# A change to a kernel

A Trainium2 kernel in raw Bass for eight cores. Each change is traced through the code before it is run; then its result is given, and at the end why.

## The inputs

From the reference program:

~~~python
D_MODEL = 4096
BATCH = 4
SEQ = 2048
DEPTH = 1
ATTN_WIDTH = D_MODEL // 2
CONV_WIDTH = D_MODEL - ATTN_WIDTH
MIX_WIDTH = ATTN_WIDTH + CONV_WIDTH
HEAD_DIM = 128
V_HEAD_DIM = 2 * HEAD_DIM
N_DIFF_HEADS = ATTN_WIDTH // V_HEAD_DIM
CONV_GROUP = 128
N_CONV_GROUPS = CONV_WIDTH // CONV_GROUP
CONV_TAPS = 31
ROPE_THETA = 500000.0
ROPE_DIM = HEAD_DIM // 4
D_FF = -(-8 * D_MODEL // (3 * 256)) * 256
Q_BLOCK = 128
Q_COLS = N_DIFF_HEADS * 2 * HEAD_DIM
K_COLS = N_DIFF_HEADS * 2 * HEAD_DIM
V_COLS = N_DIFF_HEADS * V_HEAD_DIM
GLU_COLS = 2 * CONV_WIDTH
N_IN = Q_COLS + K_COLS + V_COLS + GLU_COLS
DEEPNORM_ALPHA = (2 * DEPTH) ** 0.25
DEEPNORM_BETA = (8 * DEPTH) ** -0.25
LN_EPS = 1e-5
MAX_POS_OFFSET = 1024
kernel_name = 'hybrid_diffattn_conformer_deepnorm'
def setup_inputs(seed: int = 0) -> dict:
    key = jax.random.key(seed)
    ks = jax.random.split(key, 24)
    f32 = jnp.float32
    L, D, F = DEPTH, D_MODEL, D_FF
    def nrm(k, shape, scale):
        return jax.random.normal(k, shape, f32) * scale
    x = nrm(ks[0], (BATCH, SEQ, D), 1.0)
    offset = jax.random.randint(ks[1], (BATCH, 1), 0, MAX_POS_OFFSET, dtype=jnp.int32)
    positions = offset + jnp.arange(SEQ, dtype=jnp.int32)[None, :]
    w_in = nrm(ks[2], (L, D, N_IN), D ** -0.5)
    b_glu = nrm(ks[3], (L, GLU_COLS), 0.02)
    conv_w = nrm(ks[4], (L, CONV_TAPS, CONV_WIDTH), CONV_TAPS ** -0.5)
    conv_b = nrm(ks[5], (L, CONV_WIDTH), 0.02)
    conv_ln_g = 1.0 + nrm(ks[6], (L, CONV_WIDTH), 0.02)
    conv_ln_b = nrm(ks[7], (L, CONV_WIDTH), 0.02)
    lam_q1 = nrm(ks[8], (L, HEAD_DIM), 0.1)
    lam_k1 = nrm(ks[9], (L, HEAD_DIM), 0.1)
    lam_q2 = nrm(ks[10], (L, HEAD_DIM), 0.1)
    lam_k2 = nrm(ks[11], (L, HEAD_DIM), 0.1)
    subln_g = 1.0 + nrm(ks[12], (L, V_HEAD_DIM), 0.02)
    w_o = nrm(ks[13], (L, MIX_WIDTH, D), MIX_WIDTH ** -0.5 * DEEPNORM_BETA)
    ln1_g = 1.0 + nrm(ks[14], (L, D), 0.02)
    ln1_b = nrm(ks[15], (L, D), 0.02)
    w_gate = nrm(ks[16], (L, D, F), D ** -0.5)
    w_up = nrm(ks[17], (L, D, F), D ** -0.5)
    w_down = nrm(ks[18], (L, F, D), F ** -0.5 * DEEPNORM_BETA)
    ln2_g = 1.0 + nrm(ks[19], (L, D), 0.02)
    ln2_b = nrm(ks[20], (L, D), 0.02)
    return {'x': x, 'positions': positions, 'w_in': w_in, 'b_glu': b_glu,
            'conv_w': conv_w, 'conv_b': conv_b, 'conv_ln_g': conv_ln_g, 'conv_ln_b': conv_ln_b,
            'lam_q1': lam_q1, 'lam_k1': lam_k1, 'lam_q2': lam_q2, 'lam_k2': lam_k2,
            'subln_g': subln_g, 'w_o': w_o, 'ln1_g': ln1_g, 'ln1_b': ln1_b,
            'w_gate': w_gate, 'w_up': w_up, 'w_down': w_down, 'ln2_g': ln2_g, 'ln2_b': ln2_b}
~~~

## The kernel

This version passes the check below. Parts that the changes do not touch are left out, as marked.

~~~python
import itertools
import math
import numpy as np
import concourse.bass as bass
import concourse.mybir as mybir
from concourse.bass_utils import run_bass_kernel_spmd
F32 = mybir.dt.float32
BF16 = mybir.dt.bfloat16
I32 = mybir.dt.int32
AF = mybir.ActivationFunctionType
ALU = mybir.AluOpType
AX = mybir.AxisListType
D = 4096
S = 2048
B = 4
TA = 1088
TB = S - TA
# ... lines 18 to 20 left out
KS = 4
KL = 14
NS = (NFB - KL) // KS
NP1 = 8
ALPHA = 2.0 ** 0.25
# ... lines 26 to 30 left out
W_K = 16
# ... lines 32 to 56 left out
class Buf:
    __slots__ = ("name", "writer", "readers", "sem", "cnt", "tw", "tr", "we")
    def __init__(self, name):
        self.name = name
        self.writer = None
        self.readers = []
# ... lines 63 to 67 left out
class SemPool:
# ... lines 69 to 74 left out
    def get(self):
        if self.i == len(self.sems):
            self.sems.append(self.nc.alloc_semaphore(name=f"s{self.i}"))
# ... lines 78 to 81 left out
class Prog:
# ... lines 83 to 95 left out
    def buf(self, name, dma=False):
        b = Buf(f"{name}#{self.nid}")
        self.nid += 1
        if dma:
            b.sem = self.sempool.get()
            self.dmabufs.append(b)
        return b
    def _waits(self, eng, toks):
# ... lines 104 to 108 left out
        for t in toks:
            if t is None:
                continue
            key, sem, val, src = t
# ... lines 113 to 118 left out
        for key, (sem, val) in best.items():
            w[key] = val
            out.append((sem, val))
# ... lines 122 to 136 left out
    def ready(self, reads, writes, eng="pe"):
# ... lines 138 to 143 left out
    def _time(self, eng, reads, writes, cost):
        t0 = max(self.clock[eng], self.ready(reads, writes, eng))
# ... lines 146 to 153 left out
    def op(self, eng, fn, reads=(), writes=(), cost=0.2):
        toks = self._deps(reads, writes)
        waits = self._waits(eng, toks)
        self.ecnt[eng] += 1
        tok = ("e_" + eng, self.esem[eng], self.ecnt[eng], eng)
        self.q[eng].append((waits, [fn], (self.esem[eng], 1)))
        self._time(eng, reads, writes, cost)
        self._update(tok, reads, writes)
    def snapshot(self):
        toks = []
        for e in COMPUTE:
            if self.ecnt[e]:
                toks.append(("e_" + e, self.esem[e], self.ecnt[e], "bar"))
        for b in self.dmabufs:
            if b.cnt:
                toks.append(("d_" + b.name, b.sem, b.cnt, "bar"))
        return toks
    def dma(self, queue, fns, reads, writes, owner, nbytes=0, extra=()):
        toks = self._deps(reads, writes) + list(extra)
        waits = self._waits(queue, toks)
        owner.cnt += 16 * len(fns)
        tok = ("d_" + owner.name, owner.sem, owner.cnt, "dma")
        self.q[queue].append((waits, list(fns), (owner.sem, 16)))
        t0 = max(self.clock[queue], self.ready(reads, writes, queue))
        self.clock[queue] = t0 + 0.1 * len(fns)
        if queue == "pool":
            d = max(self.dq.get(queue, 0.0), t0) + nbytes / 315e3
            t1 = d + 2.0
        else:
            d = max(self.dq.get(queue, 0.0), t0) + nbytes / 200e3
            t1 = d + 3.0
        self.dq[queue] = d
        for b in reads:
            b.tr = max(b.tr, t1)
        for b in writes:
            b.tw = t1
            b.tr = 0.0
            b.we = "dma"
        self._update(tok, reads, writes)
# ... lines 193 to 196 left out
    def fence(self, targets, toks=None):
        toks = self.snapshot() if toks is None else toks
        for e in targets:
            self.pending[e] = self.pending[e] + list(toks)
# ... lines 201 to 211 left out
def dvc(n):
    return (150.0 + 1.042 * n) * 1e-3
def acc_(n):
    return (190.0 + 0.834 * n) * 1e-3
class Mem:
# ... lines 217 to 219 left out
        self.cur = base
        self.top = top
    def at(self, name, shape, dt, off):
        n = int(np.prod(shape[1:])) * (2 if dt == BF16 else 4)
        assert off + n <= self.top, (self.tag, name, off, n, self.top)
        return self.nc.alloc_sbuf_tensor_at(self.tag + name, list(shape), dt, offset=off), (off + n + 31) // 32 * 32
    def new(self, name, shape, dt):
        t, self.cur = self.at(name, shape, dt, self.cur)
        return t
def build_variant(nc, P, env, kind):
    tag = "ab"[kind]
    T = TB if kind else TA
    XN = XB0 if kind else TA
    XO = TA - XB0 if kind else 0
    Q0 = TA if kind else 0
    KEYS = S if kind else TA
    G = T // 2
    NCH = 1 if G <= 512 else 2
    CW = G // NCH
    wst, xto, xtp, posb, cst, tmp, yt = (env[k] for k in ("wst", "xto", "xtp", "posb", "cst", "tmp", "yt"))
    kts, qts, vsd, cvd, mts, hsd, rsd, PS = (env[k] for k in ("kts", "qts", "vsd", "cvd", "mts", "hsd", "rsd", "PS"))
    M = Mem(nc, tag, (nc.sbuf_base + 63) // 64 * 64, nc.sbuf_top)
# ... lines 242 to 253 left out
    KR = [CSTb, SETb]
    SLOT0 = M.cur
    SL = [M.at(f"sl{i}", [128, 4096], BF16, SLOT0 + 8192 * i)[0] for i in range(8)]
    SLh = [[P.buf(f"sl{i}{h}", dma=True) for h in range(2)] for i in range(8)]
    XOFF = SLOT0 + 8 * 8192
    XSZ = max(32 * XN * 2, 32 * G * 4)
    ROFF = XOFF + XSZ
# ... lines 261 to 263 left out
    BK = [PS[:, 512 * i:512 * (i + 1)] for i in range(8)]
    BKb = [P.buf(f"bk{i}") for i in range(8)]
    class Ring:
# ... lines 267 to 271 left out
        def next(self):
            r = self.ids[self.i % len(self.ids)]
            self.i += 1
            return r
    ringsl = Ring(range(4))
    ringgl = Ring(range(4, 8))
    def slot_half(s, half, widx, src_half=None):
# ... lines 279 to 284 left out
        for half in range(2):
# ... lines 286 to 293 left out
    NVST = 4
    VST = [m1.new(f"vst{i}", [128, 256], BF16) for i in range(NVST)]
    VSTb = [P.buf(f"vst{i}", dma=True) for i in range(NVST)]
    if kind:
        COSP = m1.new("cosp", [128, 1024], F32)
        SINP = m1.new("sinp", [128, 1024], F32)
        COSPb = P.buf("cossinp")
        p2_start = m1.cur
    COS = m1.new("cos", [128, XN], F32)
    SIN = m1.new("sin", [128, XN], F32)
    COSb = P.buf("cossin")
    if not kind:
        p2_start = m1.cur
# ... lines 307 to 330 left out
    def sop(eng, fn, reads=(), writes=(), cost=1.2):
        P.op(eng, fn, reads=[CSTb, TMPb, SCRb] + list(reads), writes=[SCRb, SETb] + up + list(writes), cost=cost)
# ... lines 333 to 381 left out
    class Job:
# ... lines 383 to 388 left out
        def part(self, k0, k1):
# ... lines 390 to 399 left out
            rd = [XTg[g] for g in range(k0 // 4, (k1 + 3) // 4)]
# ... lines 401 to 440 left out
    def rope(b1, b2, x0, n, CO, SI, cb, dst, dlist, d0, scale):
        y1, y2 = stgi[0] % NSTG, (stgi[0] + 1) % NSTG
        stgi[0] += 2
        p1, p2 = BK[b1][:, 0:n], BK[b2][:, 0:n]
# ... lines 445 to 458 left out
    def qk(wbase, o, dram, dlist, chunks, CO, SI, cb, scale, ring, first=None, part=None):
        dst = dram[o]
# ... lines 461 to 553 left out
    for half in range(2):
# ... lines 555 to 557 left out
        for _ in range(4):
# ... lines 559 to 568 left out
        if sum(2 for _ in js) >= 8:
            break
    for _ in kmajor([j for q in js for j in q[2:]]):
# ... lines 572 to 576 left out
        for _ in glu(g, gs[g], pre_done[g]):
            pump()
    ringp1 = Ring(range(4, 8))
# ... lines 580 to 599 left out
        for _ in ogen:
# ... lines 601 to 607 left out
        for _ in glu(g):
            pump()
    ringp1.ids = [0, 1, 5, 6, 7] if kind else [0, 1]
# ... lines 611 to 636 left out
    gview = lambda ap: ap.rearrange("p (c w) -> p c w", c=NCH)
    glslots = [SLh[i][h] for i in range(4, 8) for h in range(2)]
    def conv_ln():
        SB = [[2, 3], [6, 7]] if NCH == 2 else [[2], [4]]
        QB = [4, 5] if NCH == 2 else [3]
        def load(gi, g):
            P.dma("sp", [lambda e: e.dma_start(out=CV[:, g, :], in_=cvd[g, :, gi * G:(gi + 1) * G])], reads=[CVD[g]],
                  writes=[CVb[g]] + (glslots if gi == 0 else []), owner=CVb[g], nbytes=256 * G)
        def stats(gi, g):
            x = g % 2
            sb = SB[gi]
            yield ("until", P.ready([CVb[g]], [SQb[x]], "act"))
            P.op("act", lambda e: e.activation(out=SQ[x][:, :], in_=CV[:, g, :], func=AF.Square), reads=[CVb[g]], writes=[SQb[x]], cost=acc_(G))
            def fn(e):
                for c in range(NCH):
                    e.matmul(BK[sb[c]][:, 0:CW], lhsT=ONESC[:, :], rhs=CV[:, g, c * CW:(c + 1) * CW], start=(g == 0), stop=(g == 15))
                for c in range(NCH):
                    ins = e.matmul(BK[QB[c]][:, 0:CW], lhsT=ONESC[:, :], rhs=SQ[x][:, c * CW:(c + 1) * CW], start=(g == 0), stop=(g == 15))
                return ins
            rd, wr = [CVb[g], SQb[x]] + KR, [BKb[b] for b in sb + QB]
            yield rd, wr, lambda: P.op("pe", fn, reads=rd, writes=wr, cost=2 * mmc(G))
        def var(gi):
            sb = SB[gi]
            for c in range(NCH):
                cs = slice(c * CW, (c + 1) * CW)
                P.op("act", lambda e, c=c, cs=cs: e.activation(out=VAR[:, cs], in_=BK[sb[c]][:, 0:CW], func=AF.Square), reads=[BKb[sb[c]]], writes=[VARb], cost=acc_(CW))
                P.op("dve", lambda e, c=c, cs=cs: e.tensor_tensor(out=VAR[:, cs], in0=BK[QB[c]][:, 0:CW], in1=VAR[:, cs], op=ALU.subtract),
                     reads=[BKb[QB[c]], VARb], writes=[VARb], cost=dvc(CW))
            P.op("act", lambda e: e.activation(out=VAR[:, :], in_=VAR[:, :], func=AF.Sqrt, bias=EPSC[:, 0:1], scale=1.0), reads=[VARb] + KR, writes=[VARb], cost=acc_(G) + 1.4)
            P.op("dve", lambda e: e.reciprocal(out=VAR[:, :], in_=VAR[:, :]), reads=[VARb], writes=[VARb], cost=6.5e-3 * G)
        def norm(gi, g):
            x = g % 2
            sb = SB[gi]
            mean = PS[:, 512 * sb[0]:512 * (sb[-1] + 1)].rearrange("p (c w) -> p c w", c=NCH)[:, :, 0:CW]
            P.op("dve", lambda e: e.tensor_tensor(out=gview(YT[x][:, :]), in0=gview(CV[:, g, :]), in1=mean, op=ALU.subtract),
                 reads=[CVb[g]] + [BKb[b] for b in sb], writes=[YTb[x]], cost=dvc(G))
            P.op("dve", lambda e: e.tensor_tensor(out=YT[x][:, :], in0=YT[x][:, :], in1=VAR[:, :], op=ALU.mult),
                 reads=[YTb[x], VARb], writes=[YTb[x]], cost=dvc(G))
            P.op("act", lambda e: e.activation(out=MS[x][:, :], in_=YT[x][:, :], func=AF.Silu,
                                               scale=CST[:, C_CLNG + g:C_CLNG + g + 1], bias=CST[:, C_CLNB + g:C_CLNB + g + 1]),
                 reads=[YTb[x]] + KR, writes=[MSb[x]], cost=acc_(G) + 0.2)
            P.dma("sp", [lambda e: e.dma_start(out=mts[16 + g, :, gi * G:(gi + 1) * G], in_=MS[x][:, :])], reads=[MSb[x]], writes=[MTC[gi][g]], owner=MSb[x], nbytes=256 * G)
        ahead = 3
        for g in range(16 + ahead):
            if g < 16:
                while not conv_end[g]:
                    yield ("conv",)
                yield ("until", conv_end[g])
                load(0, g)
            if g >= ahead:
                yield from stats(0, g - ahead)
        yield None
        var(0)
        for g in range(16 + ahead):
            if g < 16:
                yield None
                norm(0, g)
                load(1, g)
            if g >= ahead:
                yield from stats(1, g - ahead)
        yield None
        var(1)
# ... lines 699 to 704 stand in the diff
        qe = min((q // 128 + 1) * 128, Q0 + T)
        qtiles.append((q, qe - q))
# ... lines 707 to 719 stand in the diff
    p3 = Mem(nc, tag + "p3", SLOT0 + 4 * 8192, SLOT0 + 8 * 8192)
    ER = [[p3.new(f"er{i}{m}", [128, 512], F32) for m in range(2)] for i in range(NEP)]
    PR_ = [p3.new(f"pr{i}", [128, 512], BF16) for i in range(NP_)]
# ... lines 723 to 728 stand in the diff
    PTb = [P.buf("pt") for _ in range(2)]
    SMn = ("nmx", "sum", "w", "lam", "f", "ss", "rs", "rr")
    SMb = [{n: P.buf(n) for n in SMn} for _ in range(4)]
    MTA = [P.buf(f"mta{h}") for h in range(8)]
    eri, pri, pti = [0], [0], [0]
    SPAIR = [2, 4]
    BT, BO = 6, 7
    loaded = set()
    held = [None, None]
    att_fence = [None]
    def head_load(h):
        if h in loaded or h > 7:
            return
        loaded.add(h)
# ... lines 743 to 745 left out
        def gather(dst, dram, n):
            fns = []
            for m in range(2):
                c = 2 * h + m
                o, j = c // 8, c % 8
                for r0, r1, s0 in ((0, 16, 16 * j), (16, 32, 128 + 16 * j), (32, 128, 256 + 96 * j)):
                    fns.append(lambda e, m=m, o=o, r0=r0, r1=r1, s0=s0: e.dma_start(out=dst[r0:r1, m, 0:n], in_=dram[o, s0:s0 + r1 - r0, 0:n]))
            return fns
        o = h // 4
        P.dma("sp", gather(QTH[x], qts, T), reads=QD[o], writes=[QTHb[x]], owner=QTHb[x], nbytes=512 * T, extra=ex)
        P.dma("sp", gather(KTH[x], kts, KEYS), reads=KD[o], writes=[KTHb[x]], owner=KTHb[x], nbytes=512 * KEYS, extra=ex)
        nf = KEYS // 128
        fns = [lambda e, i=i: e.dma_start(out=VH[x][:, i:i + 8, :], in_=vsd[h, 128 * i:128 * (i + 8), :].rearrange("(t p) c -> p t c", p=128))
               for i in range(0, nf, 8)]
        if KEYS % 128:
            fns.append(lambda e: e.dma_start(out=VH[x][0:KEYS % 128, nf, :], in_=vsd[h, 128 * nf:KEYS, :]))
        P.dma("sp", fns, reads=VD[h], writes=[VHb[x]], owner=VHb[x], nbytes=512 * KEYS, extra=ex)
    class Step:
        def __init__(self, h, i, idx):
            self.h, self.x = h, h % 2
            self.qs, self.nq = qtiles[i]
            self.q0 = self.qs - Q0
# ... lines 768 to 777 left out
        def qk(self, ci, p):
# ... lines 779 to 781 left out
            rd, wr = [QTHb[x], KTHb[x]] + KR, [BKb[bk], BKb[bk + 1]]
            def emit():
                diag = c0 <= self.dk0 < c0 + w
                for m in range(2):
                    def fn(e, m=m):
                        ins = e.matmul(BK[bk + m][0:nq, 0:w], lhsT=QTH[x][:, m, self.q0:self.q0 + nq], rhs=KTH[x][:, m, c0:c0 + w],
                                       start=True, stop=not diag)
                        if diag:
                            dw = self.kend - self.dk0
                            off = self.qs - self.dk0
                            ins = e.matmul(BK[bk + m][0:nq, self.dk0 - c0:self.kend - c0], lhsT=IDENT[:, off:off + nq], rhs=MASK[:, 0:dw],
                                           start=False, stop=True)
                        return ins
                    P.op("pe", fn, reads=rd, writes=[BKb[bk + m]], cost=mmc(w) + (0.08 if diag else 0))
# ... lines 796 to 814 left out
        def factors(self):
# ... lines 816 to 818 left out
            mm = sm[0:nq, 32:34]
# ... lines 820 to 851 left out
        def tr(self, ci):
# ... lines 853 to 856 left out
            rd, wr = [PRb[pr]] + KR, [BKb[BT]]
            def emit():
                def fn(e):
                    for j in range(nj):
                        kw = min(128, w - 128 * j)
                        ins = e.matmul(BK[BT][0:kw, j * 128:j * 128 + nq], lhsT=PR_[pr][0:nq, j * 128:j * 128 + kw], rhs=IDENT[0:nq, 0:nq],
                                       start=True, stop=True)
                    return ins
                P.op("pe", fn, reads=rd, writes=wr, cost=nj * 0.081)
            return rd, wr, emit
        def trout(self, ci):
# ... lines 868 to 874 left out
            src = BK[BT][0:kw, 0:nj * 128].rearrange("p (j q) -> p j q", j=nj)[:, :, 0:nq]
            P.op("act", lambda e: e.activation(out=PT[pt][0:kw, 0:nj, 0:nq], in_=src, func=AF.Copy),
                 reads=[BKb[BT]], writes=[PTb[pt]], cost=acc_(nj * nq))
        def pv(self, ci):
            x, nq = self.x, self.nq
            c0, w = self.chunks[ci]
            assert held[x] == self.h
# ... lines 882 to 884 left out
            rd, wr = [PTb[pt], VHb[x]], [BKb[BO]]
            def emit():
                def fn(e):
                    for j in range(nj):
                        kw = min(128, w - 128 * j)
                        ins = e.matmul(BK[BO][0:nq, 0:256], lhsT=PT[pt][0:kw, j, 0:nq], rhs=VH[x][0:kw, c0 // 128 + j, :],
                                       start=(ci == 0 and j == 0), stop=(lastc and j == nj - 1))
                    return ins
                P.op("pe", fn, reads=rd, writes=wr, cost=nj * mmc(256))
            return rd, wr, emit
        def post_a(self):
            nq, sm, sb, y = self.nq, self.sm, self.sb, self.y
            P.op("act", lambda e: e.activation(out=OC[y][0:nq, :], in_=BK[BO][0:nq, 0:256], func=AF.Copy),
                 reads=[BKb[BO]], writes=[OCb[y]], cost=acc_(256))
        def post_b(self):
            nq, sm, sb, y = self.nq, self.sm, self.sb, self.y
            P.op("act", lambda e: e.activation(out=ON[y][0:nq, :], in_=OC[y][0:nq, :], func=AF.Square, accum_out=sm[0:nq, 36:37]),
                 reads=[OCb[y]], writes=[ONb[y], sb["ss"]], cost=acc_(256) + 0.2)
# ... lines 903 to 908 left out
        def post_d(self):
            nq, sm, sb, y = self.nq, self.sm, self.sb, self.y
            P.op("dve", lambda e: e.scalar_tensor_tensor(out=ON[y][0:nq, :], in0=OC[y][0:nq, :], scalar=sm[0:nq, 38:39], in1=G8[0:nq, :],
                                                         op0=ALU.mult, op1=ALU.mult),
                 reads=[OCb[y], sb["rr"]] + KR, writes=[ONb[y]], cost=dvc(256) + 0.06)
        def ot(self):
            nq, y = self.nq, self.y
            rd, wr = [ONb[y]] + KR, [BKb[BT]]
            def emit():
                def fn(e):
                    for c in range(2):
                        ins = e.matmul(BK[BT][:, c * 128:c * 128 + nq], lhsT=ON[y][0:nq, c * 128:(c + 1) * 128], rhs=IDENT[0:nq, 0:nq],
                                       start=True, stop=True)
                    return ins
                P.op("pe", fn, reads=rd, writes=wr, cost=0.162)
# ... lines 924 to 936 stand in the diff
        work = []
        idx = 0
        for h in range(8):
            for i in range(len(qtiles)):
                st = Step(h, i, idx)
                idx += 1
                work += [(st, ci) for ci in range(len(st.chunks))]
# ... lines 944 to 949 stand in the diff
            p, er = slot % 2, slot % NEP
            if cur:
                if ci == 0 and st.q0 == 0:
                    if not has(st.h):
                        yield ("need", st.h)
                    head_load(st.h)
# ... lines 956 to 961 stand in the diff
                yield t.ot()
                t.otout()
            fa, facs = facs, None
            if fa:
                for f in fa[1][0]:
                    f()
            if cur:
                st.mx(ci, p)
            tq, trq = trq, []
            for t, c in tq:
                yield t.tr(c)
            if fa:
                for f in fa[1][1]:
                    f()
            nq_, norm = norm, []
            for t, stage in nq_:
                (t.post_a, t.post_b, t.post_c)[stage]()
                if stage < 2:
                    norm.append((t, stage + 1))
                else:
                    t.post_d()
                    otq.append(t)
            for t, c in pvq:
                yield t.pv(c)
                if c == len(t.chunks) - 1:
                    norm.append((t, 0))
            pvq = []
            if cur:
                st.exp(ci, p, er)
            for t, c in tq:
                t.trout(c)
                pvq.append((t, c))
            n = 0
            while comb and (n == 0 or len(comb) > 4):
                t, c = comb.pop(0)
                t.combine(c)
                trq.append((t, c))
                n += 1
                if n == 1 and len(comb) <= 4:
                    break
            if fa:
                for f in fa[1][2]:
                    f()
                comb += [(fa[0], c) for c in range(len(fa[0].chunks))]
# ... lines 1006 to 1060 stand in the diff
            self.bufs = [BKb[b] for b in banks]
            self.ap = PS[:, 512 * banks[0]:512 * (banks[-1] + 1)].rearrange("p (c w) -> p c w", c=NCH)[:, :, 0:CW]
        def mm(self, c):
            return BK[self.banks[c]][:, 0:CW]
    class Units:
        def __init__(self, groups):
            self.u = [Unit(g) for g in groups]
            self.i = 0
            self.pin = set()
        def next(self):
            while True:
                k = self.i % len(self.u)
                self.i += 1
                if k not in self.pin:
# ... lines 1075 to 1081 stand in the diff
        if nxt[0] is None:
            for r in fl[0]:
                nxt[0] = r
                break
            else:
                nxt[0] = False
        return nxt[0]
    def fill_step():
        if not fill_peek():
            return False
        nxt[0] = None
        fill_peek()
        return True
    def weave(gen):
        for ms in gen:
            if ms is None:
# ... lines 1098 to 1107 left out
            if ms[0] == "until":
                while P.clock["pe"] < ms[1] and fill_step():
                    pass
# ... lines 1111 to 1115 left out
            rd, wr, emit = ms
            while True:
                pe = P.clock["pe"]
                ra = P.ready(rd, wr)
# ... lines 1120 to 1127 left out
    if kind:
        while fill_step():
            pass
        ringp1.ids = list(range(8))
        for _ in vpanel(7, own_v, ringp1, kmaj=True):
            pass
        first = [load_slot(W_K + i) for i in range(4)]
        for _ in load_x(xtp, 1024):
            pass
        for _ in qk(W_K, 0, kts, KD[0], prev_k, COSP, SINP, COSPb, 1.0, ringp1, first):
            pass
        done.add(("pk", 0))
        ringp1.ids = [0, 1]
# ... lines 1141 to 1143 left out
    P.fence(("act", "dve"), att_fence[0])
    weave(attention())
    while fill_step():
        pass
    ringsl.ids = list(range(5))
    snap3 = P.snapshot()
    S0 = SLOT0 + 5 * 8192
    GB = (G * 4 + 31) // 32 * 32
    f0 = S0
    XRES, AST, SQC = [None] * 2, [None] * 2, [None] * 2
    for i in range(2):
        XRES[i], f0 = M.at(f"xres{i}", [128, G], F32, f0)
        AST[i], f0 = M.at(f"ast{i}", [128, G], F32, f0)
    SUMV, f0 = M.at("sumv", [128, G], F32, f0)
    SQV, f0 = M.at("sqv", [128, G], F32, f0)
    LTMP, f0 = M.at("ltmp", [128, G], F32, f0)
    HRB = KS * T * 2
    HR0 = SLOT0 + 4 * 8192
    RS0 = HR0 + 2 * HRB
    E0 = RS0 + 2 * T * 4
    assert f0 <= E0
    HID = [None] * 2
    for i in range(2):
        SQC[i], E0 = M.at(f"sqc{i}", [128, G], F32, E0)
        HID[i], E0 = M.at(f"hid{i}", [128, G], BF16, E0)
    assert E0 <= SLOT0 + 8 * 8192
    XRESb = [P.buf("xres", dma=True) for _ in range(2)]
    ASTb = [P.buf("ast", dma=True) for _ in range(2)]
    SQCb = [P.buf("sqc") for _ in range(2)]
    HIDb = [P.buf("hid", dma=True) for _ in range(2)]
    SUMVb, SQVb, LSTb = P.buf("sumv"), P.buf("sqv"), P.buf("lst")
    P.fence(("act", "dve", "sp", "pool"), snap3)
    UN = Units([[i] for i in range(8)] if NCH == 1 else [[2 * i, 2 * i + 1] for i in range(4)])
    GV = lambda t: gview(t[:, :])
    ln = dict(SUMV=SUMV, SQV=SQV, LTMP=LTMP, SQC=SQC, SUMVb=SUMVb, SQVb=SQVb, LSTb=LSTb, SQCb=SQCb)
    def ln_accum(dc, A, Ab):
        x = dc % 2
        SU, SV, SC = ln["SUMV"], ln["SQV"], ln["SQC"]
        SUb, SVb, SCb = ln["SUMVb"], ln["SQVb"], ln["SQCb"]
        if dc == 0:
            P.op("dve", lambda e: e.tensor_copy(out=SU[:, :], in_=A), reads=[Ab], writes=[SUb], cost=dvc(G / 2))
            P.op("act", lambda e: e.activation(out=SV[:, :], in_=A, func=AF.Square), reads=[Ab], writes=[SVb], cost=acc_(G))
        else:
            P.op("dve", lambda e: e.tensor_tensor(out=SU[:, :], in0=SU[:, :], in1=A, op=ALU.add), reads=[Ab, SUb], writes=[SUb], cost=dvc(G))
            P.op("act", lambda e: e.activation(out=SC[x][:, :], in_=A, func=AF.Square), reads=[Ab], writes=[SCb[x]], cost=acc_(G))
            P.op("dve", lambda e: e.tensor_tensor(out=SV[:, :], in0=SV[:, :], in1=SC[x][:, :], op=ALU.add), reads=[SCb[x], SVb], writes=[SVb], cost=dvc(G))
    def ln_mm(u, src, rd):
        def fn(e):
            for c in range(NCH):
                ins = e.matmul(u.mm(c), lhsT=ONESF[:, :], rhs=src[:, c * CW:(c + 1) * CW], start=True, stop=True)
            return ins
        P.op("pe", fn, reads=rd + KR, writes=u.bufs, cost=4 * mmc(G))
    def ln_stats():
        us, uq = UN.next(), UN.next()
        LT, LTb = ln["LTMP"], ln["LSTb"]
        ln_mm(us, ln["SUMV"], [ln["SUMVb"]])
        ln_mm(uq, ln["SQV"], [ln["SQVb"]])
        P.op("act", lambda e: e.activation(out=GV(LT), in_=us.ap, func=AF.Square), reads=us.bufs, writes=[LTb], cost=acc_(G))
        P.op("dve", lambda e: e.tensor_tensor(out=GV(LT), in0=uq.ap, in1=GV(LT), op=ALU.subtract), reads=uq.bufs + [LTb], writes=[LTb], cost=dvc(G))
        P.op("act", lambda e: e.activation(out=LT[:, :], in_=LT[:, :], func=AF.Sqrt, bias=EPSC[:, 0:1], scale=1.0), reads=[LTb] + KR, writes=[LTb], cost=acc_(G) + 1.4)
        P.op("dve", lambda e: e.reciprocal(out=uq.ap, in_=GV(LT)), reads=[LTb], writes=uq.bufs, cost=6.5e-3 * G)
        UN.pin = {UN.u.index(us), UN.u.index(uq)}
        return us, uq
    def ln_norm(A, Ab, us, uq):
# ... lines 1208 to 1214 stand in the diff
        ln_norm(A, ACCb[dc], us, uq)
        P.op("act", lambda e: e.activation(out=HB[gi][:, dc, :], in_=A, func=AF.Identity, scale=CST[:, C_LN1G + dc:C_LN1G + dc + 1],
                                           bias=CST[:, C_LN1B + dc:C_LN1B + dc + 1]), reads=[ACCb[dc]] + KR, writes=[HBb[gi][dc]], cost=acc_(G) + 0.2)
        P.op("act", lambda e: e.activation(out=AST[x][:, :], in_=A, func=AF.Identity, scale=AG1[:, dc:dc + 1], bias=AB1[:, dc:dc + 1]),
             reads=[ACCb[dc]] + KR, writes=[ASTb[x]], cost=acc_(G) + 0.2)
        P.dma("act", [lambda e: e.dma_start(out=rsd[dc, :, gi * G:(gi + 1) * G], in_=AST[x][:, :])], reads=[ASTb[x]], writes=[RSD[gi][dc]], owner=ASTb[x], nbytes=512 * G)
    def xres_load(dc, gi):
        x = dc % 2
        t0 = XO + gi * G
        P.dma("sp", [lambda e: e.dma_start(out=XRES[x][:, :], in_=xres_src[:, dc, t0:t0 + G])], reads=[], writes=[XRESb[x]], owner=XRESb[x], nbytes=512 * G)
    def wo_chunk(dc, gi):
        s = load_slot(W_O + dc)
        x = dc % 2
        if dc == 0:
            xres_load(0, gi)
        if dc < 31:
            xres_load(dc + 1, gi)
        u = UN.next()
        def fn(e):
            for kc in range(32):
                for c in range(NCH):
                    ins = e.matmul(u.mm(c), lhsT=SL[s][:, kc * 128:(kc + 1) * 128], rhs=HB[gi][:, mpos(kc), c * CW:(c + 1) * CW], start=(kc == 0), stop=(kc == 31))
            return ins
        P.op("pe", fn, reads=HBb[gi] + SLh[s], writes=u.bufs, cost=32 * NCH * mmc(CW))
        P.op("dve", lambda e: e.scalar_tensor_tensor(out=gview(ACC[:, dc, :]), in0=GV(XRES[x]), scalar=ALPHA, in1=u.ap, op0=ALU.mult, op1=ALU.add),
             reads=[XRESb[x]] + u.bufs, writes=[ACCb[dc]], cost=dvc(G))
        ln_accum(dc, ACC[:, dc, :], ACCb[dc])
    HSD = [[P.buf("hsd") for _ in range(NFB)] for _ in range(2)]
    hidi = [0]
    def GU(fb, groups):
        sg_, su = load_slot(W_GT + fb), load_slot(W_UP + fb)
        for gi in groups:
            ug, uu = UN.next(), UN.next()
            x = hidi[0] % 2
            hidi[0] += 1
            for s, u in ((sg_, ug), (su, uu)):
                for c in range(NCH):
                    def fn(e, s=s, u=u, c=c, gi=gi):
                        for kc in range(32):
                            ins = e.matmul(u.mm(c), lhsT=SL[s][:, kc * 128:(kc + 1) * 128], rhs=HB[gi][:, kc, c * CW:(c + 1) * CW], start=(kc == 0), stop=(kc == 31))
                        return ins
                    P.op("pe", fn, reads=HBb[gi] + SLh[s], writes=u.bufs, cost=32 * mmc(CW))
            P.op("act", lambda e, x=x, ug=ug: e.activation(out=GV(SQC[x]), in_=ug.ap, func=AF.Silu), reads=ug.bufs, writes=[SQCb[x]], cost=acc_(G))
            P.op("dve", lambda e, x=x, uu=uu: e.tensor_tensor(out=GV(HID[x]), in0=GV(SQC[x]), in1=uu.ap, op=ALU.mult),
# ... lines 1259 to 1273 stand in the diff
    us, uq = ln_stats()
    for k in range(NP1 - 1):
        for dc in range(32 * k // (NP1 - 1), 32 * (k + 1) // (NP1 - 1)):
            ln1_chunk(dc, us, uq, 1)
        GU(k + 1, [0])
    UN.pin = set()
    for fb in range(NP1):
        GU(fb, [1])
    NB = 2 * NCH
    YA, _ = M.at("ya", [128, 32, T], F32, XOFF)
    YAb = [P.buf(f"ya{i}") for i in range(32)]
    HR = [M.at(f"hr{i}", [128, KS, T], BF16, HR0 + HRB * i)[0] for i in range(2)]
    HRb = [P.buf(f"hr{i}", dma=True) for i in range(2)]
    YD = [P.buf(f"yd{q}", dma=True) for q in range(4)]
    bview = lambda ap: ap.rearrange("p (c w) -> p c w", c=NB)
    lnold = SLh[4] + XRESb + ASTb + [SUMVb, SQVb, LSTb]
    wide = [list(range(i, i + NB)) for i in range(0, 8, NB)]
    wi = [0]
    def hid_load(sp):
        P.dma("sp", [lambda e, fi=fi: e.dma_start(out=HR[sp % 2][:, fi, :], in_=hsd[KS * sp + fi, :, :][:, 0:T]) for fi in range(KS)],
              reads=[HSD[gi][KS * sp + fi] for gi in range(2) for fi in range(KS)], writes=[HRb[sp % 2]] + (lnold if sp < 2 else []), owner=HRb[sp % 2],
              nbytes=KS * 256 * T)
    def res_load(q):
        d0 = 8 * q
        old = ACCb if q < 2 else HBb[0] + HBb[1]
        P.dma("sp", [lambda e: e.dma_start(out=YA[:, d0:d0 + 8, :], in_=rsd[d0:d0 + 8, :, 0:T].rearrange("c p t -> p c t"))],
              reads=[RSD[gi][dc] for gi in range(2) for dc in range(d0, d0 + 8)], writes=YAb[d0:d0 + 8] + old, owner=YD[q], nbytes=8 * 512 * T)
# ... lines 1301 to 1309 left out
    order = [(sp, q) for h in range(2) for sp in range(2) for q in range(2 * h, 2 * h + 2)] + [(sp, q) for sp in range(2, NS) for q in range(4)]
    for sp, q in order:
        for _ in range(1):
            s = load_slot(W_DW + 4 * sp + q)
            for dcl in range(8):
                dc = 8 * q + dcl
                banks = wide[wi[0] % len(wide)]
                wi[0] += 1
                def fn(e, banks=banks, s=s, dcl=dcl, sp=sp):
                    for c in range(NB):
                        for fi in range(KS):
                            ins = e.matmul(BK[banks[c]][:, 0:CW], lhsT=SL[s][:, (dcl * KS + fi) * 128:(dcl * KS + fi + 1) * 128],
                                           rhs=HR[sp % 2][:, fi, c * CW:(c + 1) * CW], start=(fi == 0), stop=(fi == KS - 1))
                    return ins
                P.op("pe", fn, reads=[HRb[sp % 2], SLh[s][dcl // 4]], writes=[BKb[b] for b in banks], cost=KS * NB * mmc(CW))
                src = PS[:, 512 * banks[0]:512 * (banks[-1] + 1)].rearrange("p (c w) -> p c w", c=NB)[:, :, 0:CW]
                y = bview(YA[:, dc, :])
                P.op("dve", lambda e, src=src, y=y: e.tensor_tensor(out=y, in0=y, in1=src, op=ALU.add),
                     reads=[YAb[dc]] + [BKb[b] for b in banks], writes=[YAb[dc]], cost=dvc(T))
        if q == 3 and sp + 2 < NS:
            hid_load(sp + 2)
    HF0 = [RS0, HR0]
    HF = [M.at(f"hf{i}", [128, KL, G], BF16, HF0[i])[0] for i in range(2)]
    assert HF0[0] + KL * G * 2 <= SLOT0 + 8 * 8192 and KL * G * 2 <= 2 * HRB
    HFb = [P.buf(f"hf{i}", dma=True) for i in range(2)]
    WP = [M.at(f"wp{i}", [128, KL * 128], BF16, SLOT0 + 4096 * i)[0] for i in range(4)]
    WPb = [P.buf(f"wp{i}", dma=True) for i in range(4)]
    e0 = SLOT0 + 2 * 8192
    T2 = {}
    for n in ("s", "v", "l", "c0", "c1", "o0", "o1"):
        T2[n], e0 = M.at("t2" + n, [128, G], F32, e0)
# ... lines 1341 to 1345 left out
    ln.update(SUMV=T2["s"], SQV=T2["v"], LTMP=T2["l"], SQC=[T2["c0"], T2["c1"]], SUMVb=P.buf("s2"), SQVb=P.buf("v2"), LSTb=P.buf("l2"),
              SQCb=[P.buf("c2") for _ in range(2)])
    for gi in range(2):
        k0 = KS * NS
# ... lines 1350 to 1355 left out
        dc, x = n % 32, n % 4
# ... lines 1357 to 1369 left out
        gi, dc, x = n // 32, n % 32, n % 4
# ... lines 1371 to 1388 left out
    for dc in range(32):
        ln2_chunk(dc, us, uq, 1)
    P.barrier()
def build_program():
    nc = bass.Bass("TRN2", target_bir_lowering=False)
    dr = lambda n, s, dt, kind: nc.dram_tensor(n, s, dt, kind=kind).ap()
    env = dict(
        wst=dr("wst", [NSLOT * 128, 4096], F32, "ExternalInput"),
        xto=dr("xto", [D, TA], F32, "ExternalInput"),
# ... lines 1398 to 1401 left out
        kind=dr("kind", [1, 16], I32, "ExternalInput"),
# ... lines 1403 to 1408 left out
        rsd=dr("rsd", [32, 128, TA], F32, "Internal"),
        mts=dr("mts", [32, 128, TA], BF16, "Internal"),
        PS=nc.alloc_psum_tensor("ps", [128, 4096], F32),
# ... lines 1412 to 1414 left out
    for kind in range(2):
        pool.rewind()
        P = Prog(nc, pool)
# ... lines 1418 to 1465 left out
    for dc in range(32):
# ... lines 1467 to 1470 left out
    for sp in range(NS):
# ... lines 1472 to 1479 left out
def prep_inputs(inp):
# ... lines 1481 to 1500 left out
    for b in range(B):
        posb = np.ascontiguousarray(np.broadcast_to(pos[b][None, :], (128, S)))
        for kind in range(2):
            xto = np.zeros((D, TA), dtype=np.float32)
# ... lines 1505 to 1522 left out
~~~

## The check

Each version is built for the chip and then run in the instruction-level simulator with its race detector on. The run must end, and the outputs must be finite and agree with the reference within bounds. A version can fail by a data race, a semaphore race, a deadlock, NaN or inf, wrong values, a read of memory that it has not written, or a refusal by the build. The simulator fills memory that was never written with NaN and refuses most reads of bytes that still belong to an earlier tile.

## Change 1, to the kernel above

~~~diff
--- before.py
+++ after.py
@@ -699,6 +699,16 @@
         for g in range(16):
             yield None
             norm(1, g)
+    HB = [M.at(f"hb{i}", [128, 32, G], BF16, ROFF + 64 * G * i)[0] for i in range(2)]
+    ACC, _ = M.at("acc", [128, 32, G], F32, XOFF)
+    HBb = [[P.buf(f"hb{i}{k}") for k in range(32)] for i in range(2)]
+    MHd = [P.buf("mhd", dma=True) for _ in range(3)]
+    ACCb = [P.buf(f"acc{i}") for i in range(32)]
+    NXP = 3 if kind else 2
+    XRESPb = [P.buf("xresp", dma=True) for _ in range(NXP)]
+    RSD = [[P.buf("rsd") for _ in range(32)] for _ in range(2)]
+    mpos = lambda kc: (kc - 16) % 32
+    xres_src = xto.rearrange("(c p) t -> p c t", p=128)
     qtiles = []
     q = Q0
     while q < Q0 + T:
@@ -707,13 +717,19 @@
         q = qe
     NKT = -(-KEYS // 128)
     p2 = Mem(nc, tag + "p2", p2_start, nc.sbuf_top)
-    QTH = [p2.new(f"qth{i}", [128, 2, T], BF16) for i in range(2)]
-    KTH = [p2.new(f"kth{i}", [128, 2, KEYS], BF16) for i in range(2)]
-    VH = [p2.new(f"vh{i}", [128, NKT, 256], BF16) for i in range(2)]
-    MST = [p2.new(f"mst{i}", [128, 2, T], BF16) for i in range(2)]
+    QTH, KTH, VH, MST = [], [], [], []
+    for i in range(2):
+        QTH.append(p2.new(f"qth{i}", [128, 2, T], BF16))
+        KTH.append(p2.new(f"kth{i}", [128, 2, KEYS], BF16))
+        VH.append(p2.new(f"vh{i}", [128, NKT, 256], BF16))
+        MST.append(p2.new(f"mst{i}", [128, 2, T], BF16))
+    assert p2.cur - p2_start >= 0 and ROFF + 64 * G <= p2_start + 4 * T + 4 * KEYS + 512 * NKT + 4 * T
     ON = [p2.new(f"on{i}", [128, 256], BF16) for i in range(2)]
     SMALL = [p2.new(f"small{i}", [128, 40], F32) for i in range(4)]
     XRESP = [p2.new(f"xresp{i}", [128, G], F32) for i in range(2)]
+    if kind:
+        assert p2_start - ROFF >= 36 * G
+        XRESP.append(M.at("xresp2", [128, G], F32, ROFF + 32 * G)[0])
     NEP, NP_ = 7, 3
     PT = [p2.new(f"pt{i}", [128, 4, 128], BF16) for i in range(2)]
     OC = [None, p2.new("oc1", [128, 256], F32)]
@@ -723,6 +739,7 @@
     OC[0] = p3.new("oc0", [128, 256], F32)
     OCb = [P.buf(f"oc{i}") for i in range(2)]
     QTHb, KTHb, VHb, MSTb = ([P.buf(n, dma=True) for _ in range(2)] for n in ("qth", "kth", "vh", "mst"))
+    set0 = [QTHb[0], KTHb[0], VHb[0], MSTb[0]]
     ONb = [P.buf("on") for _ in range(2)]
     ERb = [[P.buf("er") for _ in range(2)] for _ in range(NEP)]
     PRb = [P.buf("pr") for _ in range(NP_)]
@@ -924,13 +941,23 @@
             return rd, wr, emit
         def otout(self):
             nq, y, z = self.nq, self.y, self.h % 2
-            src = BK[BT][:, 0:256].rearrange("p (c q) -> p c q", c=2)[:, :, 0:nq]
-            P.op("act", lambda e: e.activation(out=MST[z][:, :, self.q0:self.q0 + nq], in_=src, func=AF.Copy),
-                 reads=[BKb[BT]], writes=[MSTb[z]], cost=acc_(256))
+            view = BK[BT][:, 0:256].rearrange("p (c q) -> p c q", c=2)
+            n0 = min(max(G - self.q0, 0), nq) if self.h == 7 else 0
+            if n0:
+                k0 = mpos(14)
+                P.op("act", lambda e: e.activation(out=HB[0][:, k0:k0 + 2, self.q0:self.q0 + n0], in_=view[:, :, 0:n0], func=AF.Copy),
+                     reads=[BKb[BT]], writes=HBb[0][k0:k0 + 2] + set0, cost=acc_(2 * n0))
+            if n0 < nq:
+                P.op("act", lambda e: e.activation(out=MST[z][:, :, self.q0 + n0:self.q0 + nq], in_=view[:, :, n0:nq], func=AF.Copy),
+                     reads=[BKb[BT]], writes=[MSTb[z]], cost=acc_(2 * (nq - n0)))
             if self.last:
                 h = self.h
-                P.dma("sp", [lambda e: e.dma_start(out=mts[2 * h:2 * h + 2, :, 0:T].rearrange("c d t -> d c t"), in_=MST[z][:, :, :])],
+                t0 = G if h == 7 else 0
+                P.dma("sp", [lambda e: e.dma_start(out=mts[2 * h:2 * h + 2, :, t0:T].rearrange("c d t -> d c t"), in_=MST[z][:, :, t0:T])],
                       reads=[MSTb[z]], writes=[MTA[h]], owner=MSTb[z], nbytes=512 * T)
+    def mix_early():
+        P.dma("sp", [lambda e, q=q: e.dma_start(out=HB[0][:, mpos(q):mpos(q) + 7, :], in_=mts[q:q + 7, :, 0:G].rearrange("c p t -> p c t")) for q in (0, 7)],
+              reads=MTA[0:7], writes=[HBb[0][mpos(k)] for k in range(14)] + set0 + VSTb + [COSPb if kind else COSb], owner=MHd[0], nbytes=14 * 256 * G)
     need = {h: [("pk", h // 4), ("pv", h)] if kind else [("k", h // 4), ("v", h), ("q", h // 4)] for h in range(8)}
     has = lambda h: all(n in done for n in need.get(h, []))
     def attention():
@@ -944,6 +971,7 @@
         comb, trq, pvq, norm, otq = [], [], [], [], []
         facs = None
         slot = since = 0
+        early = [False]
         while slot < len(work) or comb or trq or pvq or norm or otq or facs:
             cur = work[slot] if slot < len(work) else None
             st, ci = cur if cur else (None, None)
@@ -956,6 +984,9 @@
                 since = since + 1 if st.q0 or ci else 0
                 if since >= 8 and st.h < 7 and has(st.h + 1):
                     head_load(st.h + 1)
+                if st.h == 7 and since >= 8 and MTA[6].writer is not None and not early[0]:
+                    early[0] = True
+                    mix_early()
                 yield st.qk(ci, p)
             oq, otq = otq, []
             for t in oq:
@@ -1006,55 +1037,62 @@
             if cur and ci == len(st.chunks) - 1:
                 facs = (st, st.factors())
             slot += 1
-    HB = [M.at(f"hb{i}", [128, 32, G], BF16, ROFF + 64 * G * i)[0] for i in range(2)]
-    ACC, _ = M.at("acc", [128, 32, G], F32, XOFF)
-    HBb = [[P.buf(f"hb{i}{k}") for k in range(32)] for i in range(2)]
-    MHd = [P.buf("mhd", dma=True) for _ in range(2)]
-    ACCb = [P.buf(f"acc{i}") for i in range(32)]
-    XRESPb = [P.buf("xresp", dma=True) for _ in range(2)]
-    mpos = lambda kc: (kc - 16) % 32
-    xres_src = xto.rearrange("(c p) t -> p c t", p=128)
-    def mix_load(half, gi, over=()):
+    def mix_load(half, gi, over=(), place=None):
         tsl = slice(gi * G, (gi + 1) * G)
         k0 = 16 * half
+        hb = gi if place is None else place
         rd = MTC[gi] if half else MTA
-        P.dma("sp", [lambda e, q=q: e.dma_start(out=HB[gi][:, mpos(k0 + 4 * q):mpos(k0 + 4 * q) + 4, :], in_=mts[k0 + 4 * q:k0 + 4 * q + 4, :, tsl].rearrange("c p t -> p c t"))
-                     for q in range(4)], reads=rd, writes=[HBb[gi][mpos(k)] for k in range(k0, k0 + 16)] + list(over), owner=MHd[gi], nbytes=16 * 256 * G)
-    def wo_half(gi, half, units, XR, XRb, first):
-        tsl = slice(gi * G, (gi + 1) * G)
+        P.dma("sp", [lambda e, q=q: e.dma_start(out=HB[hb][:, mpos(k0 + 4 * q):mpos(k0 + 4 * q) + 4, :], in_=mts[k0 + 4 * q:k0 + 4 * q + 4, :, tsl].rearrange("c p t -> p c t"))
+                     for q in range(4)], reads=rd, writes=[HBb[hb][mpos(k)] for k in range(k0, k0 + 16)] + list(over), owner=MHd[1 + hb], nbytes=16 * 256 * G)
+    def wo_half(gi, half, units, XR, XRb, mode):
         k0 = 16 * half
+        hb = gi if mode == "second" else 0
         s = None
         for dc in range(32):
             if dc % 2 == 0:
                 s = ringsl.next()
             hh = dc % 2
+            x = dc % len(XR)
             slot_half(s, hh, W_O + dc, half)
-            if first:
-                x = dc % 2
-                P.dma("sp", [lambda e, x=x, dc=dc: e.dma_start(out=XR[x][:, :], in_=xres_src[:, dc, XO + tsl.start:XO + tsl.stop])], reads=[], writes=[XRb[x]], owner=XRb[x],
-                      nbytes=512 * G)
-            banks = [units.next() for _ in range(NCH)] if first else None
-            u = None if first else units.next()
+            if mode != "second":
+                for d in (range(len(XR)) if dc == 0 else (dc + len(XR) - 1,) if dc + len(XR) <= 32 else ()):
+                    y, t0 = d % len(XR), XO + gi * G
+                    P.dma("sp", [lambda e, y=y, d=d, t0=t0: e.dma_start(out=XR[y][:, :], in_=xres_src[:, d, t0:t0 + G])], reads=[], writes=[XRb[y]], owner=XRb[y], nbytes=512 * G)
+            elif gi:
+                if dc == 0:
+                    part_load(0)
+                if dc < 31:
+                    part_load(dc + 1)
+            woven = mode != "second"
+            banks = [units.next() for _ in range(NCH)] if woven else None
+            u = None if woven else units.next()
             for c in range(NCH):
-                out, ob = (BK[banks[c]][:, 0:CW], [BKb[banks[c]]]) if first else (u.mm(c), u.bufs)
+                out, ob = (BK[banks[c]][:, 0:CW], [BKb[banks[c]]]) if woven else (u.mm(c), u.bufs)
                 for k1 in range(0, 16, 4):
-                    rd = [SLh[s][hh]] + [HBb[gi][mpos(k0 + k)] for k in range(k1, k1 + 4)]
+                    rd = [SLh[s][hh]] + [HBb[hb][mpos(k0 + k)] for k in range(k1, k1 + 4)]
                     yield rd, ob
                     def fn(e, out=out, s=s, hh=hh, k1=k1, c=c):
                         for k in range(k1, k1 + 4):
                             ins = e.matmul(out, lhsT=SL[s][:, hh * 2048 + k * 128:hh * 2048 + (k + 1) * 128],
-                                           rhs=HB[gi][:, mpos(k0 + k), c * CW:(c + 1) * CW], start=(k == 0), stop=(k == 15))
+                                           rhs=HB[hb][:, mpos(k0 + k), c * CW:(c + 1) * CW], start=(k == 0), stop=(k == 15))
                         return ins
                     P.op("pe", fn, reads=rd, writes=ob, cost=4 * mmc(CW))
-                if first:
+                if woven:
                     cs = slice(c * CW, (c + 1) * CW)
-                    P.op("dve", lambda e, x=x, cs=cs, out=out, dc=dc: e.scalar_tensor_tensor(out=ACC[:, dc, cs], in0=XR[x][:, cs], scalar=ALPHA, in1=out,
-                                                                                      op0=ALU.mult, op1=ALU.add),
-                         reads=[XRb[x]] + ob, writes=[ACCb[dc]], cost=dvc(CW))
-            if not first:
+                    dst, db = (ACC[:, dc, cs], ACCb[dc]) if mode == "first" else (XR[x][:, cs], XRb[x])
+                    P.op("dve", lambda e, x=x, cs=cs, out=out, dst=dst: e.scalar_tensor_tensor(out=dst, in0=XR[x][:, cs], scalar=ALPHA, in1=out,
+                                                                                              op0=ALU.mult, op1=ALU.add),
+                         reads=[XRb[x]] + ob, writes=[db], cost=dvc(CW))
+            if mode == "memory":
+                P.dma("sp", [lambda e, x=x, dc=dc: e.dma_start(out=rsd[dc, :, G:2 * G], in_=XR[x][:, :])], reads=[XRb[x]], writes=[RSD[1][dc]], owner=XRb[x], nbytes=512 * G)
+            if mode == "second":
                 a = gview(ACC[:, dc, :])
-                P.op("dve", lambda e, a=a, u=u: e.tensor_tensor(out=a, in0=a, in1=u.ap, op=ALU.add), reads=[ACCb[dc]] + u.bufs, writes=[ACCb[dc]], cost=dvc(G))
+                i0, ib = (gview(XR[x][:, :]), [XRb[x]]) if gi else (a, [ACCb[dc]])
+                P.op("dve", lambda e, a=a, u=u, i0=i0: e.tensor_tensor(out=a, in0=i0, in1=u.ap, op=ALU.add), reads=ib + u.bufs, writes=[ACCb[dc]], cost=dvc(G))
                 ln_accum(dc, ACC[:, dc, :], ACCb[dc])
+    def part_load(dc):
+        x = dc % 2
+        P.dma("sp", [lambda e: e.dma_start(out=XRES[x][:, :], in_=rsd[dc, :, G:2 * G])], reads=[RSD[1][dc]], writes=[XRESb[x]], owner=XRESb[x], nbytes=512 * G)
     class Unit:
         def __init__(self, banks):
             self.banks = banks
@@ -1075,7 +1113,10 @@
                     return self.u[k]
     def wo_pre():
         mix_load(1, 0, RTb + STGb + VSTb + [COSPb if kind else COSb])
-        yield from wo_half(0, 1, ringp1, XRESP, XRESPb, True)
+        yield from wo_half(0, 1, ringp1, XRESP, XRESPb, "first")
+        if kind:
+            mix_load(1, 1, place=0)
+            yield from wo_half(1, 1, ringp1, XRESP, XRESPb, "memory")
     fl = [itertools.chain(ogen, () if kind else wo_pre())]
     nxt = [None]
     def fill_peek():
@@ -1208,7 +1249,6 @@
         a = gview(A)
         P.op("dve", lambda e: e.tensor_tensor(out=a, in0=a, in1=us.ap, op=ALU.subtract), reads=[Ab] + us.bufs, writes=[Ab], cost=dvc(G))
         P.op("dve", lambda e: e.tensor_tensor(out=a, in0=a, in1=uq.ap, op=ALU.mult), reads=[Ab] + uq.bufs, writes=[Ab], cost=dvc(G))
-    RSD = [[P.buf("rsd") for _ in range(32)] for _ in range(2)]
     def ln1_chunk(dc, us, uq, gi):
         x = dc % 2
         A = ACC[:, dc, :]
@@ -1259,15 +1299,23 @@
                  reads=[SQCb[x]] + uu.bufs, writes=[HIDb[x]], cost=dvc(G))
             P.dma("sp", [lambda e, x=x, gi=gi: e.dma_start(out=hsd[fb, :, gi * G:(gi + 1) * G], in_=HID[x][:, :])], reads=[HIDb[x]], writes=[HSD[gi][fb]], owner=HIDb[x],
                   nbytes=256 * G)
-    mix_load(0, 0)
-    mix_load(1, 1)
+    if not kind:
+        mix_load(1, 1)
     mix_load(0, 1)
-    for _ in wo_half(0, 0, UN, XRES, XRESb, False):
+    for _ in wo_half(0, 0, UN, XRES, XRESb, "second"):
         pass
     us, uq = ln_stats()
+    second = wo_half(1, 0, UN, XRES, XRESb, "second") if kind else None
     for dc in range(32):
         ln1_chunk(dc, us, uq, 0)
-        wo_chunk(dc, 1)
+        if kind:
+            for _ in range(4 * NCH):
+                next(second)
+        else:
+            wo_chunk(dc, 1)
+    if kind:
+        for _ in second:
+            pass
     UN.pin = set()
     ringsl.ids = list(range(4))
     GU(0, [0])
~~~

### Trace

1. The diff, hunk by hunk.
 - HB, ACC, HBb, MHd (now three), ACCb, XRESPb (three for `kind` 1) and RSD are created before attention.
 - QTH/KTH/VH/MST are allocated one set at a time. A third XRESP tile goes at `ROFF + 32 * G` for `kind` 1, with two asserts.
 - `set0` lists the four buffers of set 0.
 - `otout` of head 7 sends columns below G straight to HB[0]. Its store covers only G:T.
 - `mix_early` loads mts chunks 0..13 into HB[0] on sp, during head 7.
 - `attention` gains the `early` flag and the call.
 - `mix_load` takes `place`. `wo_half` has modes first, memory and second. `part_load` reads partial sums from rsd.
 - `wo_pre` of `kind` 1 adds a "memory" pass for group 1. The old RSD line goes.
 - The tail drops `mix_load(0, 0)` and, for `kind` 1, interleaves `second` with `ln1_chunk`.

2. Sizes. For `kind` 0, T = 1088 and G = 544, so NCH = 2 and CW = 272. For `kind` 1, T = 960 and G = 480, so NCH = 1. One HB position is 2G bytes. HB[0] spans ROFF to ROFF+64G. `mpos(0)` = 16, `mpos(13)` = 29, `mpos(14)` = 30 and `mpos(16)` = 0.

3. Head 7 output: do the columns split correctly? For `kind` 0 the tile with q0 = 512 has nq = 128, so n0 = 32: HB gets columns 512..543 and MST the rest. For `kind` 1 the first tile is 1088..1152 (64 rows), then 128 each. At q0 = 448, n0 = 32, which ends at 480 = G. Later tiles have n0 = 0. The store reads MST[1] at G:T only, all written by head 7. ScalarE reads PSUM and writes bf16 to SBUF, which is legal. The split closes.

4. Does head 7's direct write hit live data of head 6? Positions 30 and 31 end at ROFF+64G, and the assert places that within set 0 or below it. The op lists `set0` in writes, so it waits for the readers of QTH[0], KTH[0], VH[0] and for the MST[0] store. Steps are processed in order, so head 6's `pv` and `otout` are already recorded. Closed by `writes=HBb[0][k0:k0 + 2] + set0`.

5. Is `mix_early` always called? For `kind` 0, nine tiles up to 1088 keys, assuming 512-wide chunks, give 1+1+1+1+2+2+2+2+3 = 15 slots in head 7. Head 6's last step ends in slot L. Factors run at L+1, combines at L+2..L+4, the last `tr` at L+5, `pv` at L+6, post a, b, c at L+7..L+9 and `otout` at L+10. The check comes before `otout`, so the call falls at L+11, head 7 index 10, with since = 10. That is before 14. `kind` 1 has about 28 slots. The chunk construction is left out, but the printed pipeline leaves room.

6. Does `mix_early` read complete data? `reads=MTA[0:7]` covers chunks 0..13, two per head. Head 7 supplies chunks 14 and 15 directly. Its two starts write positions 16..22 and 23..29. The source closes.

7. What lies under `mix_early`'s destination in `kind` 1? Positions 16..29 are ROFF+32G to ROFF+60G, bytes 15360 to 28800 past ROFF. `XRESP.append(M.at("xresp2", [128, G], F32, ROFF + 32 * G)[0])` occupies 4G bytes, 15360 to 17280: exactly positions 16 and 17, that is attention chunks 0 and 1. Only the assert `p2_start - ROFF >= 36 * G` guards it, and that keeps it off the set tiles, not off HB[0].

8. Is XRESP[2] tied to those positions by a buffer? Its accesses name only `XRESPb[2]`. The writes of `mix_early` are HBb[0][16..29], `set0`, VSTb and COSPb. XRESPb[2] is absent. The filler in turn never names HBb[0][16] or [17] for its XR loads. So neither direction has a dependency.

9. Could another wait order them? Run the "memory" pass with len(XR) = 3. At dc = 0, d = 0, 1, 2 are loaded. At dc = 14, d = 16 goes to slot 1. At dc = 27, d = 29 goes to slot 2, and waits for the store of dc = 26. At dc = 29, d = 31 goes to slot 1. The store of dc = 29 reads XR[2] and raises XRESPb[2]'s semaphore. No later load goes to slot 2, since dc + 3 <= 32 stops at d = 31. The next printed wait on that value is `snap3`, after attention and the remaining filler.

10. Both DMAs are issued from sp. Does that order them? The Trainium skill's DMA page says that completion is not FIFO per issuing engine, that nothing orders DMAs across the 16 engines, and that the semaphore is the ordering available. Hence the write of positions 16 and 17 is not ordered after the store's read, even if the filler ended long before.

11. If the filler has not ended by `mix_early`, the case is worse. A later `e.dma_start(out=XR[y][:, :]` for y = 2, and the DVE op in "memory" mode writing XR[2], go over chunks 0 and 1 already loaded. `weave(attention())` lets filler run at any slot, and `while fill_step(): pass` runs the rest after attention. The lines that install the filler for `kind` 1 (1141 to 1143) are left out, but `if kind:` inside `wo_pre` and its "memory" pass exist for it. `second` needs the resulting RSD data.

12. Is the first load of XRESP[2] ordered after the phase 1 tiles there? `mix_load(1, 0, RTb + STGb + VSTb + ...)` is issued on sp before it, and its waits stall sp before the later load. This side closes, for the buffers named there.

13. HB[0] reuse: `mix_load(1, 1, place=0)` writes HBb[0][0..15] and waits for the PE reads of the "first" pass. "memory" reads with hb = 0. After attention, "second" for group 0 reads positions 16..31 of HB[0], and for group 1 those of HB[1], loaded by `mix_load(0, 1)`. The indices agree.

14. Interleaving: with NCH = 1, `second` has 4 yields per dc. The DVE write of ACC[0] runs on the fifth `next`, after `ln1_chunk(1)`. The reads of ACC[0] by `ln1_chunk(0)` are tracked by ACCb[0]. `part_load` reads RSD[1][dc] after the store that wrote it, and `ln1_chunk(..., 1)` overwrites rsd later through the same buffer. The pinned units are skipped by `UN.next`. This closes.

15. `kind` 0 keeps two XRESP tiles beyond set 1. Its HB[0] positions 16 and 17 have no such alias. Whether RT or STG reach past ROFF+32G cannot be formed, because those allocations are left out.

16. Weighing: the one fault with printed evidence is the alias of XRESP[2] and HB[0] positions 16 and 17 in `kind` 1. On every schedule the last slot 2 store and `mix_early` lack a shared buffer or wait. On schedules with late filler, loads and DVE writes collide too, and chunks 0 and 1 would also be wrong. A race report is met before any comparison of outputs. The remaining doubt is a wait in an unseen line, or filler that is never installed as `wo_pre`. A data race is forecast.

Verdict before the run: it fails with a data race (chance of passing: 20 in 100).

### Result

The version failed with a data race.

~~~text
RaceCondition: Single-core race (core 0)
WRITE(bhb0_228) without proper synchronization with prior op WRITE(bxresp2_247) which is DVE instruction #1853, but this WRITE is only synchronized with DVE instructions through #1847. The current op is SDMA packets on HWDGE queue of SP (qSPDynamicHW) engines 0,1,2,3,4,5,6,7,8,9,10,11,12,13,14,15 (#308 on engine 0).
Prior Instruction I-103573 : DVE TensorScalarPtr out=[dt.float32@bxresp2_247_set:[[480, 128], [1, 480]]] in=[dt.float32@bxresp2_247_set:[[480, 128], [1, 480]], 1.189207115002721, dt.float32@ps_set:[[4096, 128], [1, 480]]] op0=AluOpType.mult reverse0=False op1=AluOpType.add reverse1=False apply_transpose=False is_tensor_scalar_addr=False is_scalar_tensor_tensor=True is_tensor_tensor_scan=False negate_second_output=False  update:S[s2]++1
Current Instruction I-114757 :  SP DMACopy out=[dt.bfloat16@bhb0_228_set+7680:[[15360, 128], [480, 7], [1, 480]]] in=[dt.bfloat16@mts_set:[[1088, 128], [139264, 7], [1, 480]]] queue=qSPDynamicHW mode=Copy oob_is_err=True cce_op=AluOpType.bypass single_packet=False ant_dge_precooked=True  update:S[s59]+=16
~~~

## Trying a fix

Steps 7 to 11 found this fault: SP's `bhb0_228` write at offset 7680 (position 16) meets DVE #1853's "memory" result in `bxresp2_247`, with DVE synchronized only through #1847. `XRESPb[2]` must order it, and filler must finish first, or later loads would overwrite chunks 0 and 1.

~~~diff
--- before.py
+++ after.py
@@ -958,5 +958,5 @@
     def mix_early():
         P.dma("sp", [lambda e, q=q: e.dma_start(out=HB[0][:, mpos(q):mpos(q) + 7, :], in_=mts[q:q + 7, :, 0:G].rearrange("c p t -> p c t")) for q in (0, 7)],
-              reads=MTA[0:7], writes=[HBb[0][mpos(k)] for k in range(14)] + set0 + VSTb + [COSPb if kind else COSb], owner=MHd[0], nbytes=14 * 256 * G)
+              reads=MTA[0:7], writes=[HBb[0][mpos(k)] for k in range(14)] + set0 + VSTb + [COSPb if kind else COSb] + XRESPb[2:], owner=MHd[0], nbytes=14 * 256 * G)
     need = {h: [("pk", h // 4), ("pv", h)] if kind else [("k", h // 4), ("v", h), ("q", h // 4)] for h in range(8)}
     has = lambda h: all(n in done for n in need.get(h, []))
@@ -985,5 +985,5 @@
                 if since >= 8 and st.h < 7 and has(st.h + 1):
                     head_load(st.h + 1)
-                if st.h == 7 and since >= 8 and MTA[6].writer is not None and not early[0]:
+                if st.h == 7 and since >= 8 and MTA[6].writer is not None and not early[0] and not (kind and fill_peek()):
                     early[0] = True
                     mix_early()
@@ -1187,4 +1187,6 @@
     while fill_step():
         pass
+    if not MHd[0].cnt:
+        mix_early()
     ringsl.ids = list(range(5))
     snap3 = P.snapshot()
~~~

`XRESPb[2:]` makes the load wait for the last DVE write and store of slot 2, and is empty for `kind` 0. The `fill_peek()` guard keeps every `kind` 1 use of slot 2 before the load. If filler outlasts head 7, the call before `snap3` still fills positions 16 to 29, since `MHd[0].cnt` is then zero. No space changes. The risks are the left-out filler installation, an initial `cnt` assumed zero, and a second fault in the interleaved tail. Chance of passing: 77 in 100.

The patched version passed the check.

The run confirms that the three hunks together pass; the patched version was not run on a chip. The patch cures the fault. No run tested the guard or `XRESPb[2:]` alone, nor shows which `mix_early` call `kind` 1 takes. It gives up the early load's overlap with `kind` 1 filler. `mix_early` still omits `RTb` and `STGb`, which `wo_pre` names; whether `kind` 0 needs them rests on left-out allocations.

## Why change 1 failed

Tiles placed by raw offset get no order from their shared bytes. The order comes from the tokens of the buffers that an access names in `self._deps(reads, writes)`, whose body is left out, or from a fence or another wait that covers the earlier access. The detector's pair is step 11's case. "memory" mode issues its SP store right after each DVE op, and that store must wait for the op. SP had not yet waited for the reported op, so it was likely recorded after `mix_early`, by filler still running in head 7 or later. A buffer name alone would then order the accesses but let filler overwrite chunks 0 and 1.

Before the change neither the third tile nor `mix_early` existed.

A chip would be harmed: partial sums and attention chunks share bytes, and nothing orders a DVE write on them against the DMA write of `mix_early` without a wait. Filler recorded after the load can also replace chunks 0 and 1 before they are read.

The trace in hindsight. Steps 7 and 8 decided it: the byte overlap 15360 to 17280 and the missing `XRESPb[2]` both recount correctly. Step 11 holds the reported pair; steps 9, 10 and 16 put the last SP store first, a pair without a wait too but not the one named. Step 10 went too far. Within one ring a later packet's write does come after an earlier packet's read, and the store and `mix_early` both use SP's queue and 128 partitions. If each partition rides the same engine in both, that read is safe without a wait. Nothing of the kind orders the DVE write that was reported, or two DMA writes.

The failing run settles that the filler with the "memory" pass is installed for `kind` 1, and that no unseen wait orders the reported pair. The patched version passed and showed no second fault.

Step 5 rested on assumed 512-wide chunks, steps 12 and 15 on left-out allocations.

To carry over. When a change places a scratch tile by raw offset inside a region that another new early load fills, compare the byte ranges and check that a shared buffer, a fence, another wait or an explicit drain orders every pair of accesses on them of which at least one writes, unless it is a read and a later write whose shared bytes ride one ring, as above. Check also that no filler work recorded after the load writes those bytes before they are read, since a wait alone does not keep the data.
